# A change to a kernel

A Trainium2 kernel in raw Bass. Each change is traced through the code before it is run; then its result is given, and at the end why.

## The inputs

From the reference program:

~~~python
D_MODEL = 1024
BATCH = 1
SEQ = 2048
DEPTH = 2
CHUNK = 64
D_MIX = D_MODEL
HEAD_DIM = 64
ATT_WIDTH = D_MIX // 2
ATT_HEADS = ATT_WIDTH // HEAD_DIM
ATT_KV_HEADS = ATT_HEADS // 4
ATT_GROUP = ATT_HEADS // ATT_KV_HEADS
KV_WIDTH = ATT_KV_HEADS * HEAD_DIM
WINDOW = 128
WINDOW_CHUNKS = WINDOW // CHUNK
POOL_WIDTH = D_MIX // 4
POOL_WINDOWS = (2, 4, 8, 16)
POOL_GROUPS = len(POOL_WINDOWS)
POOL_GROUP_DIM = POOL_WIDTH // POOL_GROUPS
RET_WIDTH = D_MIX // 4
RET_HEADS = RET_WIDTH // HEAD_DIM
ROPE_BASE = 10000.0
IN_SIZES = (ATT_WIDTH, KV_WIDTH, KV_WIDTH, POOL_WIDTH, RET_WIDTH, RET_WIDTH, RET_WIDTH, RET_WIDTH)
D_IN = sum(IN_SIZES)
IN_SPLITS = [int(s) for s in np.cumsum(IN_SIZES)[:-1]]
N_EXPERTS = 32
N_EXPERT_GROUPS = 8
EXPERTS_PER_GROUP = N_EXPERTS // N_EXPERT_GROUPS
TOP_K = 2
D_EXPERT = D_MODEL // 2
EPS = 1e-6
kernel_name = "hybrid_swa_pool_retention_grouped_moe"
_drawn_inputs = setup_inputs
def setup_inputs(seed: int = 0) -> dict:
    key = jax.random.key(seed)
    ks = jax.random.split(key, 16)
    f32 = jnp.float32
    n = lambda k, shape, sc: jax.random.normal(k, shape, f32) * sc
    return {
        "x": n(ks[0], (BATCH, SEQ, D_MODEL), 1.0),
        "norm_mix": 1.0 + n(ks[1], (DEPTH, D_MODEL), 0.1),
        "w_in": n(ks[2], (DEPTH, D_MODEL, D_IN), D_MODEL ** -0.5),
        "q_norm": 1.0 + n(ks[3], (DEPTH, HEAD_DIM), 0.1),
        "k_norm": 1.0 + n(ks[4], (DEPTH, HEAD_DIM), 0.1),
        "sinks": n(ks[5], (DEPTH, ATT_HEADS), 0.5),
        "pool_w": n(ks[6], (DEPTH, POOL_GROUPS, POOL_GROUP_DIM, POOL_GROUP_DIM), POOL_GROUP_DIM ** -0.5),
        "pool_scale": 1.0 + n(ks[7], (DEPTH, POOL_WIDTH), 0.1),
        "w_out": n(ks[8], (DEPTH, D_MIX, D_MODEL), 0.5 * D_MIX ** -0.5),
        "norm_ffn": 1.0 + n(ks[9], (DEPTH, D_MODEL), 0.1),
        "router_w": n(ks[10], (D_MODEL, N_EXPERTS), D_MODEL ** -0.5),
        "router_b": n(ks[11], (N_EXPERTS,), 0.01),
        "w_gate": n(ks[12], (DEPTH, N_EXPERTS, D_MODEL, D_EXPERT), D_MODEL ** -0.5),
        "w_up": n(ks[13], (DEPTH, N_EXPERTS, D_MODEL, D_EXPERT), D_MODEL ** -0.5),
        "w_down": n(ks[14], (DEPTH, N_EXPERTS, D_EXPERT, D_MODEL), 0.5 * D_EXPERT ** -0.5),
    }
def setup_inputs(seed=0):
    import zlib
    import numpy as np
    out = dict(_drawn_inputs(seed))
    spreads = {}
    factors = {'sinks': 6.636}
    for name, (base, spread) in spreads.items():
        noise = np.random.default_rng([zlib.crc32(name.encode()), seed]).standard_normal(out[name].shape)
        drawn = base * np.exp(spread * noise) if base else spread * noise
        out[name] = __import__('jax').numpy.asarray(drawn.astype(out[name].dtype))
    for name, factor in factors.items():
        out[name] = (out[name] * factor).astype(out[name].dtype)
    return out
~~~

## The kernel

This version passes the check below. Parts that the changes do not touch are left out, as marked.

~~~python
from contextlib import ExitStack
import numpy as np
import concourse.bass as bass
from concourse import mybir
P = 128
SEQ, D, DEPTH = 2048, 1024, 2
TILES = SEQ // P
DC = D // P
DIN = 2048
HD = 64
QW, KVW, UW, RW = 512, 128, 256, 256
Q0, K0, V0 = 0, QW, QW + KVW
# ... lines 13 to 113 left out
    both = lambda a: np.concatenate([a, a], 1)[:, :, None]
# ... lines 115 to 127 left out
def program(nc, x, small, w_in, w_out, w_gate, w_up, w_down, consts_d, rot_d, pads_d, out):
# ... lines 129 to 134 left out
    with ExitStack() as ctx:
# ... lines 136 to 139 left out
        bank = [ctx.enter_context(nc.psum_tensor(f"bank{i}", [P, 512], F32)) for i in range(8)]
# ... lines 141 to 146 left out
        ident, before, ones, causal = (const(n) for n in ("ident", "before", "ones", "causal"))
# ... lines 148 to 249 left out
        sums_ready, pe_sumsq, row_norm = sem("sums_ready"), sem("pe_sumsq"), sem("row_norm")
# ... lines 251 to 266 left out
        sumsq_f, hT_ready = sem("sumsq_f"), sem("hT_ready")
# ... lines 268 to 272 left out
        pe_ykv, kvd_read, ysq_ready, z_ready = sem("pe_ykv"), sem("kvd_read"), sem("ysq_ready"), sem("z_ready")
# ... lines 274 to 358 left out
        def _(e):
# ... lines 360 to 362 left out
            for l in range(DEPTH):
# ... lines 364 to 408 left out
                def clear():
                    if l == 0:
                        wait_alone(e, x_adds, 1)
                        for k in range(-2, PADS // P):
                            e.dma_start(hrows[SEQ + k * P:SEQ + (k + 1) * P, :], h2n).then_inc(pad_rows, 16)
                            if k >= 0:
                                e.dma_start(out[SEQ + k * P:SEQ + (k + 1) * P, :], h2n).then_inc(pad_rows, 16)
                    e.dma_start(table.rearrange("(p n) k -> p (n k)", p=P),
                                pads_d.rearrange("(p n) k -> p (n k)", p=P)).then_inc(table_clear, 16)
                def store_made(i):
                    wait_alone(e, made_ready, l * 8 + i + 1)
                    k = (0, 1, 2, 1, 0, 2, 1, 2)[i]
                    e.dma_start(wt[i * P:i * P + P, :], made[k]).then_inc(made_stored[k], 16)
                def load_block(k):
                    j = k % 7
                    if k >= FACTORED_BLOCKS:
                        n, d = (k - FACTORED_BLOCKS) // 2, 4 * ((k - FACTORED_BLOCKS) % 2)
                    else:
                        n, d = 2 * (k // 7 % 2) + (j == 5), 4 * (j in (1, 5))
                    if k < FACTORED_BLOCKS and j in (2, 3, 4, 6):
                        i = k // 7 % 2 * 4 + {4: 0, 3: 1, 2: 2, 6: 3}[j]
                        src = wt[i * P:i * P + P, :]
                    else:
                        src = w_in[bass.ds(l, 1), n, :, d * 512:(d + 4) * 512].rearrange("o p c -> p (o c)")
                    e.dma_start(ring[k % SLOTS].rearrange("p d c -> p (d c)"), src).then_inc(ring_full[k % SLOTS], 16)
                def store_x(s, b):
                    t0 = l * TILES + s
                    wait_alone(e, x_new, t0 * 2)
                    e.dma_start(out[rows(s - 1), :], xr[1 - b]).then_inc(x_stored, 16)
                    if s < TILES - 1:
                        if s > 1:
                            wait_alone(e, h2T_ready, t0 - 1)
                        wait_alone(e, x_stored, t0 * 16)
                        for a in range(4):
                            e.dma_start(hq[32 * a:32 * a + 32, :].rearrange("p (g c) -> p g c", g=4),
                                        out[rows(s - 1), PIECE * a:PIECE * a + PIECE].rearrange("(g s) c -> s g c", g=4)).then_inc(hq_full, 16)
                def step(s, b, front, back, tail):
                    t0 = l * TILES + s
                    if s == TILES:
                        wait_alone(e, slots_written, (t0 - 2) * 32)
                        wait_alone(e, chosen_ready, l + 1)
                        chosen0 = e.value_load(chosen[0:1, 0:1], min_val=0, max_val=NE - 1)
                        e.dma_start(tab[:, 0, 0, :], table[bass.ds(e.snap(chosen0 * STRIDE), P), :]).then_inc(early_in, 16)
                        wait_alone(e, prod_done, (l + 1) * PRODS)
                        load_weights(chosen0, 0)
                        store_x(TILES - 1, 1 - b)
                    if s in FACTORED:
                        wait_alone(e, prod_done, prod_of(l, s, 0))
                        load_block((s - 2) * 7 + SLOTS)
                    if tail:
                        wait_alone(e, h2n_ready, t0 - 1)
                        if s == TILES:
                            wait_alone(e, rows0_in, h0 + 16)
                        e.dma_start(hrows[rows(s - 2), :], h2n if s <= TILES else hq).then_inc(h_stored, 16)
                    if front:
                        if tail:
                            wait_alone(e, rope_ready, t0 - 1)
                        e.dma_start(rt[b].rearrange("p n h d -> p (n h d)"), rot_d[rows(s), :]).then_inc(rt_full[b], 16)
                        if s == 0:
                            load_rest()
                            wait_alone(e, hT_ready, t0 + 2)
                            load_pieces(2)
                            for i in range(4):
                                store_made(i)
                            wait_alone(e, hT_ready, t0 + 3)
# ... lines 474 to 480 stand in the diff
                    if s == 1:
                        for k, n in enumerate((2, 3, 3)):
                            wait_alone(e, made_stored[k], (l + 1) * n * 16)
                        wait_alone(e, prod_done, whole_prod(l, 2, 1))
                        for k in range(SLOTS):
                            load_block(k)
                        wait_alone(e, prod_done, whole_prod(l, 2, 3))
                        load_x(xr[b], xr_full[b], s)
                    if s in FACTORED:
                        for j in range(1, 7):
                            wait_alone(e, prod_done, prod_of(l, s, j))
                            load_block((s - 2) * 7 + j + SLOTS)
                    if s == TILES - 2:
                        for n in range(2):
                            wait_alone(e, prod_done, whole_prod(l, TILES - 1, n))
                            for k in range(2):
                                load_block(FACTORED_BLOCKS + SLOTS + 2 * n + k)
# ... lines 498 to 503 stand in the diff
                    for g in range(2):
                        for k, w in enumerate((w_gate, w_up)):
                            src = w[bass.ds(l, 1), bass.ds(i, 1), :, :].rearrange("o u (p d) f -> p (o u d) f", d=DC)
                            e.dma_start(wexp[:, b, g, k * 2048:(k + 1) * 2048].rearrange("p (d f) -> p d f", d=4),
                                        src[:, 4 * g:4 * g + 4, :]).then_inc(w_full[g][b], 16)
                    if n is not None:
                        wait_alone(e, down_done, n + 1)
                    for k in range(2):
                        src = w_down[bass.ds(l, 1), bass.ds(i, 1), k * 256:(k + 1) * 256, :]
                        e.dma_start(wexp[:, b, 2, k * 2048:(k + 1) * 2048].rearrange("p (f c) -> p f c", f=2),
                                    src.rearrange("o u (f p) c -> p (o u f) c", p=P)).then_inc(w_full[2][b], 16)
                steps(e, step)
                def load_table(i, slot, full):
                    w, g = WIDTHS[i], GROUPS[i]
                    for a in range(4):
                        e.dma_start(tab[32 * a:32 * a + w // g, i, 0:g, :], table[bass.ds(slot, w), :].rearrange(
                            "(g s) c -> s g c", g=g)).then_inc(full, 16)
                    if BY_ROWS[i]:
                        e.dma_start(tab[:, i, GMAX - 1, :], table[bass.ds(slot, P), :]).then_inc(full, 16)
                def load_table0(slot):
                    e.dma_start(tab0[:, :], table[bass.ds(slot, P), :]).then_inc(tab0_in, 16)
                wait_alone(e, order_ready, l + 1)
                second = e.value_load(order[0:1, 1:2], min_val=0, max_val=NE - 1)
                wait_alone(e, slots_written, (l + 1) * TILES * 32)
                wait_alone(e, h_stored, (l + 1) * TILES * 16)
                load_table(1, e.snap(second * STRIDE), tab_full[1])
                load_weights(second, 1, h0 * 2 + 1)
                load_table0(e.snap(e.value_load(chosen[0:1, 0:1], min_val=0, max_val=NE - 1) * STRIDE))
                R = read_rounds(e, l)
                with e.Fori(0, R) as r:
                    h = e.snap(halves)
                    wait_alone(e, x_adds, h * 2 + 1)
                    def expert(i, half, b, w):
                        n = h * 2 + i
                        wait_alone(e, gu_done, n * 2 + 2)
                        if i == 0:
                            with e.If(r > 0):
                                first = e.value_load(order[0:1, 0:1], min_val=0, max_val=NE - 1)
                                load_table0(e.snap(first * STRIDE + r * w))
                                following = e.value_load(order[0:1, 1:2], min_val=0, max_val=NE - 1)
                                load_table(1, e.snap(following * STRIDE + r * WIDTHS[1]), tab_full[1])
                                load_weights(first, b, n)
                            return
                        if i < NE - 1:
                            following = e.value_load(order[0:1, i + 1:i + 2], min_val=0, max_val=NE - 1)
                            load_table(i + 1, e.snap(following * STRIDE + r * WIDTHS[i + 1]), tab_full[(i + 1) % 4])
                        if i == 1:
                            with e.If(r > 0):
                                load_weights(e.value_load(order[0:1, 1:2], min_val=0, max_val=NE - 1), b, n)
                        else:
                            load_weights(e.value_load(order[0:1, i:i + 1], min_val=0, max_val=NE - 1), b, n)
                    experts(expert)
                    e.reg_add(halves, halves, NE // 2)
            wait_alone(e, x_adds, e.snap(halves) * 2 + 1)
            e.wait_ge(x_stored, DEPTH * TILES * 16)
            e.wait_ge(h_stored, DEPTH * TILES * 16)
            e.wait_ge(table_clear, DEPTH * 16)
            e.wait_ge(pad_rows, PAD_STORES * 16)
        @block.gpsimd
        def _(e):
            e.memset(h2n, 0.0)
            for k in range(2):
                e.memset(v0w[k], 0.0)
            e.memset(kTr, 0.0)
            e.drain().then_inc(x_adds, 1)
# ... lines 569 to 584 left out
            for l in range(DEPTH):
                def step(s, b, front, back, tail):
                    t0 = l * TILES + s
                    o = 1 - b
                    if back:
# ... lines 590 to 593 left out
                    if front:
# ... lines 595 to 599 left out
                        if back:
# ... lines 601 to 615 left out
                        if back:
# ... lines 617 to 650 left out
                    if s == TILES:
                        wait_alone(e, early_in, (l + 1) * 16)
                        wait_alone(e, h_stored, (t0 - 2) * 16)
                        wait_alone(e, hT_ready, (l + 1) * TILES)
# ... lines 655 to 729 left out
        def _(e):
# ... lines 731 to 735 left out
            for l in range(DEPTH):
# ... lines 737 to 777 left out
                def step(s, b, front, back, tail):
# ... lines 779 to 809 left out
                    if back:
# ... lines 811 to 826 left out
                    if back:
# ... lines 828 to 864 left out
                    if tail and not back:
# ... lines 866 to 870 left out
                    if tail and not back:
# ... lines 872 to 876 left out
                    if front and s >= LATE:
                        u_in()
                    if back:
# ... lines 880 to 883 left out
                    if front and s < LATE:
                        u_in()
                    if tail and back and s != TILES:
# ... lines 887 to 891 left out
                    if back:
# ... lines 893 to 901 left out
                    if back:
# ... lines 903 to 973 left out
        def _(e):
# ... lines 975 to 1011 left out
            for l in range(DEPTH):
# ... lines 1013 to 1029 left out
                def turn_of(t):
# ... lines 1031 to 1037 left out
                    e.drain().then_inc(hT_ready, 1)
# ... lines 1039 to 1066 left out
                def qk_sums(s):
                    wait_columns(e.wait_ge, l, s, 0)
                    wait_columns(e.wait_ge, l, s, 1)
                    v.tensor_tensor(sq, rows_of(s)[:, 0:640], rows_of(s)[:, 0:640], ALU.mult)
                    e.drain()
                    v.tensor_reduce(stat[:, 52:62], sq.rearrange("p (h d) -> p h d", h=10), X, ALU.add)
                    e.drain()
                    if s >= LATE:
                        return
                    if s < 2:
                        rstd(stat[:, 52:62], (stat[:, 52:62], HD))
                        return
                    e.wait_ge(sumsq_2, l * TILES + s - 1)
                    rstd(stat[:, 52:63], (stat[:, 52:62], HD), (stat[:, 62:63], D))
                    v.tensor_scalar(stat[:, 1:2], stat[:, 62:63], -1.0, None, ALU.mult).then_inc(r2_ready, 1)
                    h2n_of(s - 1, stat[:, 62:63])
# ... lines 1083 to 1113 left out
                    else:
                        e.wait_ge(h_stored, (l * TILES + s - 1) * 16)
                    v.tensor_scalar(h2n, xr[(s - 1) % 2], factor, None, ALU.mult).then_inc(h2n_ready, 1)
                def norm_2(s):
                    e.wait_ge(sumsq_2, l * TILES + s)
                    rstd(stat[:, 5:6], (stat[:, 4:5], D))
                    v.tensor_scalar(stat[:, 1:2], stat[:, 5:6], -1.0, None, ALU.mult).then_inc(r2_ready, 1)
                    if s < TILES:
                        h2n_of(s, stat[:, 5:6])
                def add_blocks(s):
                    ahead = (s + 1) // 2 % 2
                    e.wait_ge(prod_done, whole_prod(l, 2, 3) if s == 1 else prod_of(l, s, 5))
                    first, second = by_d(blocks_12[ahead]), by_d(blocks_22[ahead])
                    v.tensor_tensor(sums_of[0], by_d(block_21), second, ALU.add)
                    v.tensor_tensor(sums_of[2], first[:, 0:4], by_d(block_21), ALU.subtract)
                    e.drain()
                    v.tensor_tensor(sums_of[1], sums_of[0], first[:, 0:4], ALU.subtract)
                    e.drain()
                    v.tensor_tensor(sums_of[3], first[:, 4:8], sums_of[1], ALU.subtract)
                    e.drain().then_inc(sums_ready, 1)
                def add_x(s, o, k):
                    e.wait_ge(pe_oproj, (l * TILES + s - 1) * 2 + k + 1)
                    if k == 0:
                        e.wait_ge(xr_full[o], half_count(l, s - 1, o))
                    cols = slice(512 * k, 512 * k + 512)
                    v.tensor_tensor(xr[o][:, cols], xr[o][:, cols], bIP[k][:, :], ALU.add).then_inc(x_new, 1)
                def step(s, b, front, back, tail):
                    t0 = l * TILES + s
                    o = 1 - b
                    def h2T_in():
                        if s < TILES:
                            e.wait_ge(hq_full, (l * (TILES - 2) + s - 1) * 64)
                            v.transpose(h2T.rearrange("p d (g n) -> p g d n", g=4), hq)
                        else:
                            e.wait_ge(pe_h2T, l * 2 + s - TILES + 1)
                            v.tensor_copy(h2T[:, 0:4], bA[:, :].rearrange("p (d n) -> p d n", d=4))
                        e.drain().then_inc(h2T_ready, 1)
                    if s == 0:
                        if l > 0:
                            v.tensor_copy(first_at[:, 0:1], tab[:, NE - 1, GMAX - 1, 0:1])
                            e.drain()
                            v.tensor_scalar(spots[0], const("entries"), first_at[:, 0:1], None, ALU.is_equal).then_inc(last_spots, 1)
                        e.wait_ge(gmix8_full, (l + 1) * 16)
                        e.wait_ge(pe_x0, l + 1)
                        v.tensor_tensor(by_d(whole_hT(0))[:, 4:8], bD[:, :].rearrange("p (d n) -> p d n", d=4),
                                        bc(gmix8[:, 4:8].unsqueeze(2), [P, 4, P]), ALU.mult)
                        e.drain().then_inc(hT_ready, 1)
                        begin_layer()
                        e.wait_ge(sumsq_f, l * TILES + 1)
                        rstd(stat[:, 0:1], (xss[:, 0:1], D))
                        e.nop().then_inc(row_norm, 1)
                        hT_of(1)
                        qk_sums(0)
                        qk_scaled(0)
                        for i in range(4):
                            make(i)
                        hT_of(2)
                        for i in range(4, 8):
                            make(i)
                        e.wait_ge(made_stored[1], (l + 1) * 48)
                        qkr_turn(0)
                        hT_of(3)
                    if s == 1:
                        for k, n in enumerate((2, 3, 3)):
                            e.wait_ge(made_stored[k], (l + 1) * n * 16)
# ... lines 1179 to 1185 stand in the diff
                    if back:
                        e.wait_ge(pe_scores, t0)
                        for k in range(2):
                            v.tensor_tensor(iT.rearrange("p (j a) n -> p a j n", a=2)[:, k],
                                            (bE, bF)[k][:, 0:256].rearrange("p (j n) -> p j n", j=2),
                                            bc(causal.unsqueeze(1), [P, 2, P]), ALU.mult)
                        e.drain().then_inc(inner_ready, 1)
                        if isinstance(s, int) and s == 1:
                            for k in range(2):
                                v.memset((bC, bD)[k][:, :].rearrange("p (g c n) -> p g c n", g=2, c=2)[:, :, 0, 64:128], -3e38)
                            e.drain()
                        for k in range(2):
                            v.tensor_reduce(stat[:, 8 + 4 * k:12 + 4 * k], (bC, bD)[k][:, :].rearrange("p (g n) -> p g n", g=4),
                                            X, ALU.max)
                        e.drain()
                        v.tensor_tensor(stat[:, 8:16], stat[:, 8:16], sink, ALU.max)
                        e.drain()
# ... lines 1203 to 1208 stand in the diff
                        else:
                            norm_2(TILES)
                            e.wait_ge(pe_numbers, l + 1)
                            spot(0)
                    if s == TILES:
                        add_x(TILES - 1, b, 1)
                    if back:
                        e.wait_ge(tanh_gate, t0)
                        v.scalar_tensor_tensor(out=sg, in0=eg, scalar=1.0, in1=rows_of(s - 1)[:, RG0:RG0 + RW],
                                               op0=ALU.add, op1=ALU.mult).then_inc(silu_ready, 1)
                        e.wait_ge(exp_done, t0)
                        v.tensor_tensor(stat[:, 24:32], stat[:, 24:32], stat[:, 40:48], ALU.add)
                        e.drain()
                        v.reciprocal(stat[:, 24:32], stat[:, 24:32])
                        e.drain()
                        v.tensor_tensor(pr.rearrange("p a g n -> p (a g) n"), pr.rearrange("p a g n -> p (a g) n"),
                                        bc(stat[:, 24:32].unsqueeze(2), [P, 8, P]), ALU.mult).then_inc(probs_ready, 1)
                    if front and back and s < LATE:
                        qk_scaled(s)
                    if back:
                        e.wait_ge(pe_ykv, t0)
                        v.tensor_tensor(kv, bB[:, 0:128].rearrange("p (j e) -> p j e", j=2), state[o], ALU.add)
                        e.drain().then_inc(kvd_read, 1)
                        v.tensor_tensor(state[b], kv, bc(const("gamma").unsqueeze(2), [P, 2, HD]), ALU.mult)
                    if s in FACTORED:
                        finish_columns(s, 1)
                    if back:
                        e.wait_ge(ysq_ready, t0)
                        v.tensor_reduce(stat[:, 48:52], ysq.rearrange("p a j e -> p (a j) e"), X, ALU.add)
                        e.drain()
                        if s + 3 < TILES:
                            e.wait_ge(pe_sumsq, l * (TILES - 1) + s + 3)
                            rstd(zrf, (stat[:, 48:52], HD), (bB[:, 256:260], D))
                        elif front and s >= LATE:
                            rstd(stat[:, 48:62], (stat[:, 48:62], HD))
                        else:
                            rstd(zr, (stat[:, 48:52], HD))
                        factors = stat[:, 48:52] if front and s >= LATE else zr
                        for k in range(2):
                            v.tensor_tensor(z[:, k], (bE, bF)[k][:, 256:384].rearrange("p (h e) -> p h e", h=2),
                                            bc(factors[:, 2 * k:2 * k + 2].unsqueeze(2), [P, 2, HD]), ALU.mult)
                        e.drain().then_inc(z_ready, 1)
                    if front and s >= LATE:
                        qk_scaled(s)
                    if s == TILES:
                        h2T_in()
                        norm_2(TILES - 1)
                    if tail and s < TILES:
                        route(l, s, b)
                    elif s > TILES:
                        pick_experts(l, s)
                    if s == TILES:
                        pick_experts(l, s)
                    if s in FACTORED:
                        finish_columns(s, 2)
                    if s > 0 and s + 3 < TILES:
                        norm_of(s + 3)
                    if back and tail and s < TILES - 1:
                        place(l, s, b)
                    if s > 0 and s + 3 < TILES:
                        turn_of(s + 3)
                    if back and s < TILES - 1:
                        add_x(s, o, 0)
                        if s == TILES - 2:
                            choose()
# ... lines 1274 to 1284 left out
                    elif tail and not back:
# ... lines 1286 to 1494 left out
        def _(e):
# ... lines 1496 to 1506 left out
            for l in range(DEPTH):
# ... lines 1508 to 1531 left out
                def step(s, b, front, back, tail):
# ... lines 1533 to 1535 left out
                    def whole(t, n, part=(0, DC)):
                        if part[0] == 0:
                            if 0 < t < WHOLE and n == 0:
                                e.wait_ge(hT_ready, l * TILES + t + 1)
                            if t == TILES - 1:
                                e.wait_ge(hT_ready, (l + 1) * TILES)
                                e.wait_ge(x_new, (t0 - 2) * 2 + n % 2 + 1)
                            elif n >= 2:
                                e.wait_ge(act_out, whole_out(l, t, n - 2))
                            elif t > 0:
                                e.wait_ge(act_out, whole_out(l, t - 1, n + 2))
                        hT = by_d(whole_hT(t))
                        for d in range(*part):
                            if t == 0 and n == 0 and d == 4:
                                e.wait_ge(hT_ready, l * TILES + 1)
                            if t == 0 and n == 0 and d < 4:
                                e.wait_ge(first_half, l * 4 + d + 1)
                            if t == 0 and n < 2 and d % 2 == 0:
                                e.wait_ge((win0_full, win1_full)[n][d // 2], (l + 1) * 16)
                            if t == 0 and n > 1 and d == 0:
                                e.wait_ge(win_full[n], (l + 1) * 16)
                            if t < WHOLE:
                                weights = win[:, n, d]
                            else:
                                k = FACTORED_BLOCKS + 2 * n + d // 4
                                if d % 4 == 0:
                                    e.wait_ge(ring_full[k % SLOTS], slot_full(l, k))
                                weights = ring[k % SLOTS][:, d % 4]
                            i = mm(bIP[n % 2][:, :], hT[:, d], weights, start=(d == 0), stop=(d == DC - 1))
                        if part[1] == DC:
                            i.then_inc(prod_done, 1)
                    def factor(j):
# ... lines 1568 to 1570 left out
                        if j == 0:
                            e.wait_ge(hT_ready, l * TILES + second + 1)
# ... lines 1573 to 1593 left out
                    def fill(u):
                        if s == 1:
                            whole(2, u // 2, (u % 2 * 4, u % 2 * 4 + 4))
                        if s in FACTORED and u < 7:
                            factor(u)
                        if s in (TILES - 2, TILES - 1) and u in (0, 2, 3, 6):
                            m = (0, 2, 3, 6).index(u)
                            whole(TILES - 1, 2 * (s - TILES + 2) + m // 2, (m % 2 * 4, m % 2 * 4 + 4))
                    def sumsq(t):
                        e.wait_ge(sumsq_f, l * TILES + t + 1)
                        e.wait_ge(hT_ready, l * TILES + t)
                        if back and s > 1:
                            e.wait_ge(kvd_read, t0 - 1)
                        for a in range(4):
                            i = mm(bB[32 * a:32 * a + 32, 256:260], const("fold"), xss, start=True, stop=True)
                        i.then_inc(pe_sumsq, 1)
# ... lines 1610 to 1620 left out
                    def rank(t0, bank=bE):
                        e.wait_ge(picks_ready, t0 - 1)
                        mm(bank[:, 384:416], before, pick, start=True, stop=True)
                        mm(bank[:, 416:448], ones, pick, start=True, stop=True).then_inc(pe_rank, 1)
                    def h2T_turn(o):
                        for d in range(DC):
                            dst = (bA, bB)[d // 4][:, (d % 4) * P:(d % 4) * P + P]
                            for a in range(4):
                                at = a * PIECE + d * 32
                                i = mm(dst[32 * a:32 * a + 32], xr[o][:, at:at + 32], ident, start=True, stop=True)
                        i.then_inc(pe_h2T, 1)
                    def project(t1, o, k, part):
                        for n in range(*part):
                            d = (4, 5, 0, 1, 2, 3, 6, 7)[n]
                            if n == 0:
                                e.wait_ge(wout_full, (l + 1) * 16)
                                wait_alone(e, pool_ready, t1)
                            if n == 2:
                                e.wait_ge(attn_ready, t1)
                            if n == 6:
                                e.wait_ge(ycT_ready, t1)
                            i = mm(bIP[k][:, :], dT[o][:, d - 4] if d in (4, 5) else mixT[:, d],
                                   wout[:, d, 512 * k:512 * k + 512], start=(n == 0), stop=(n == DC - 1))
                        if part[1] == DC:
                            i.then_inc(pe_oproj, 1)
                    def router_parts():
                        e.wait_ge(h2T_ready, t0 - 1)
                        if s >= TILES:
                            e.wait_ge(h2T_half, l * 2 + s - TILES + 1)
                        for d in range(DC):
                            i = mm(bA[32 * (d % 4):32 * (d % 4) + 32, 0:P], rw[:, d], h2T[:, d], start=(d < 4), stop=(d >= 4))
                        i.then_inc(pe_parts, 1)
                    def router_fold():
                        e.wait_ge(parts_read, t0 - 1)
                        mm(bA[:, 256:288], logits4, const("fold"), start=True, stop=True).then_inc(pe_router, 1)
                    if s == TILES:
                        e.wait_ge(act_out, whole_out(l, TILES - 1, 2))
                        project(t0 - 1, b, 0, (0, DC))
                        e.wait_ge(kvd_read, t0 - 1)
                        rank(t0 - 1, bA)
                        e.wait_ge(act_out, whole_out(l, TILES - 1, 3))
                    def banks_free():
                        if not first:
                            e.wait_ge(pT_ready, t0 - 1)
                            e.wait_ge(ycT_ready, t0 - 1)
                        if tail:
                            e.wait_ge(rank_read, t0 - 2 if s == TILES else t0 - 1)
                    if s == TILES:
                        banks_free()
                        e.wait_ge(qk_ready, t0)
                        for j in range(4):
                            tr(bC[:, j * P:(j + 1) * P], qn[:, j * P:(j + 1) * P])
                        for g in range(2):
                            tr(bD[:, g * P:(g + 1) * P], kn[:, g * P:(g + 1) * P])
                        e.wait_ge(rope_ready, t0)
                        for j in range(4):
                            i = tr(bE[:, j * P:(j + 1) * P], rk_last[:, j * P:(j + 1) * P])
                        i.then_inc(pe_qkrT, 1)
                    def fold(j):
                        e.wait_ge(par_full, (l + 1) * 16)
                        e.wait_ge(wout_full, (l + 1) * 16)
                        e.wait_ge(maps_ready, l + 1)
                        for k in range(2):
                            i = mm((bC, bD, bE, bF)[2 * j + k][:, :], pw[:, j], wout[:, 4 + j, 512 * k:512 * k + 512], start=True, stop=True)
                        i.then_inc(pe_fold, 1)
# ... lines 1686 to 1693 stand in the diff
                        whole(1, 1)
                        fold(0)
                        fold(1)
                        whole(1, 2)
                        u_turn()
                        whole(1, 3)
                        sumsq(3)
                    fill(0)
                    fill(1)
                    if s == TILES:
                        project(t0 - 1, b, 1, (0, 4))
                    if back:
                        if first:
                            e.wait_ge(uT_ready, t0)
                        if s == TILES:
                            e.wait_ge(last_turned, l + 1)
                        else:
                            banks_free()
                            e.wait_ge(qkr_turned, l * (TILES - 1) + s)
                        for g in range(2):
                            for c in range(2):
                                for a in range(2):
                                    ph = slice(64 * a, 64 * a + 64)
                                    q = qT[ph, c, g].rearrange("p j n -> p (j n)")
                                    at = (2 * g + c) * P
                                    dst = (bC, bD)[a]
                                    if c == 0:
                                        f = kTr[ph, g].rearrange("p c r n -> p (c r) n")
                                        keys = f[:, o:4 - o:3 - 2 * o]
                                    else:
                                        keys = kTr[ph, g, :, o]
                                    mm(dst[:, at:at + P].rearrange("p (c n) -> p c n", c=2), q, keys, start=True, stop=True)
                        if not first:
                            e.wait_ge(attn_ready, t0 - 1)
                            e.wait_ge(z_ready, t0 - 1)
                        for j in range(2):
                            for a in range(2):
                                ph = slice(64 * a, 64 * a + 64)
                                mm((bE, bF)[a][:, j * P:(j + 1) * P], rT[ph, 2 + j], rT[ph, j], start=True, stop=True)
                        for j in range(2):
                            for a in range(2):
                                ph = slice(64 * a, 64 * a + 64)
                                i = mm(y_at(a, j), rT[ph, j], state[o][ph, j], start=False, stop=False, skip_group_check=True)
                        i.then_inc(pe_scores, 1)
                    if s == TILES:
                        project(t0 - 1, b, 1, (4, DC))
                    if tail and not back:
                        e.wait_ge(x_new, (t0 - 1) * 2)
                        e.wait_ge(kvd_read, t0 - 1)
                        h2T_turn(b)
                        mm(bF[:, 0:P], ones, causal, start=True, stop=True).then_inc(pe_numbers, 1)
                    fill(2)
                    fill(3)
# ... lines 1747 to 1754 stand in the diff
                        for h in range(4):
                            ph = slice(64 * (h % 2), 64 * (h % 2) + 64)
                            mm(bB[ph, 64 * (h // 2):64 * (h // 2) + 64], keys_of[:, 64 * h:64 * h + 64],
                               rv[:, 64 * h:64 * h + 64], start=True, stop=True)
                        e.wait_ge(inner_ready, t0)
                        for a in range(2):
                            for j in range(2):
# ... lines 1762 to 1767 stand in the diff
                        router_fold()
                    if s == TILES:
                        for k in range(2):
                            e.wait_ge(x_new, (t0 - 2) * 2 + k + 1)
                            project(t0, o, k, (0, 2))
# ... lines 1773 to 1779 stand in the diff
                            e.wait_ge(uT_ready, t0 + 1)
                        for a in range(2):
                            for g in range(4):
                                i = tr((bC, bD)[a][:, g * P:(g + 1) * P], pr[:, a, g])
                        i.then_inc(pe_pT, 1)
                    fill(6)
                    if back:
                        e.wait_ge(pT_ready, t0)
                        e.wait_ge(vw_ready, t0)
                        e.wait_ge(z_ready, t0)
                        for g in range(2):
                            for c in range(2):
                                for a in range(2):
                                    ph = slice(64 * a, 64 * a + 64)
                                    val = (v0w[o] if c == 0 else rows_of(s - 1)[:, V0:V0 + KVW])[:, 64 * g:64 * g + 64]
                                    dst = bF[ph, :].rearrange("p (j n) -> p j n", j=4)[:, 2 * g:2 * g + 2, 64 * c:64 * c + 64]
                                    i = mm(dst, val, prT[:, a, 2 * g + c], start=True, stop=True)
                        i.then_inc(pe_pv, 1)
                        e.wait_ge(yc_ready, t0)
                        for j in range(2):
                            i = tr(bE[:, j * P:(j + 1) * P], yc[:, j * P:(j + 1) * P])
                        i.then_inc(pe_ycT, 1)
                    fill(7)
                    if back and s < TILES - 1:
                        for k in range(2):
                            if s == 1:
                                e.wait_ge(act_out, whole_out(l, 2, 2 + k))
                            elif s in FACTORED:
                                e.wait_ge(*((dve_out, dve_of(l, s, 2)) if k else (act_out, act_of(l, s, 3))))
                            else:
                                e.wait_ge(act_out, whole_out(l, TILES - 1, k))
                            project(t0, o, k, (0, DC))
                            if k == 0 and tail:
                                rank(t0)
                    elif s == TILES:
                        project(t0, o, 0, (2, 6))
                        router_parts()
                        project(t0, o, 0, (6, DC))
                        router_fold()
                        project(t0, o, 1, (2, DC))
                        rank(t0)
                    elif tail:
                        if not back:
                            rows_turn(e.snap(turns))
                            add_spots(0)
                            idle_products(7)
                            e.wait_ge(rank_read, t0 - 1)
                            rank(t0)
                            idle_products(4)
                            add_spots(1).then_inc(pe_rows0, 1)
                            idle_products(7)
                def rows_turn(turn):
                    wait_alone(e, rows0_in, turn * 16 + 16)
                    for d in range(DC):
                        dst = (bC, bIP1)[d // 4][:, d % 4 * P:d % 4 * P + P]
                        for a in range(4):
                            at = a * PIECE + d * 32
                            j = mm(dst[32 * a:32 * a + 32], rows0[:, at:at + 32], ident, start=(d % 4 == 0), stop=True,
                                   skip_group_check=True)
                    return j
                def add_spots(k):
                    e.wait_ge(columns_ready, l * 2 + k + 1)
                    e.wait_ge(spots_ready, l * 2 + k + 1)
                    for d in range(DC):
                        j = mm((bC, bIP1)[d // 4][:, d % 4 * P:d % 4 * P + P], by_column[k][:, d * P:d * P + P], spots[k], start=False, stop=True, skip_group_check=True)
# ... lines 1845 to 1928 left out
~~~

## The check

Each version is built for the chip and then run in the instruction-level simulator with its race detector on. The run must end, and the outputs must be finite and agree with the reference within bounds. A version can fail by a data race, a semaphore race, a deadlock, NaN or inf, wrong values, a read of memory that it has not written, or a refusal by the build. The simulator fills memory that was never written with NaN and refuses most reads of bytes that still belong to an earlier tile. The race detector takes semaphore waits and drains, with what follows from them, as order. Queue order serves between TensorE's matmuls and transposes, except in the row-tile case below; on another engine it does not order a compute instruction's write after an earlier compute instruction's read, whatever the distance. It also counts as data races, when nothing orders them, two engines on one PSUM bank and 32-partition quadrant, reads included; two matmuls from different row tiles of one tiling mode into one bank and quadrant; and two Pool instructions in which different Q7 cores both read or both write the same 16 partitions, the cores being counted from each operand's start partition. A wait on an engine's compute instruction covers its earlier compute instructions. Most reads of SBUF or PSUM bytes last written under another tensor's name are refused, padding included.

## Change 1, to the kernel above

~~~diff
--- before.py
+++ after.py
@@ -474,7 +474,6 @@
                             load_pieces(3)
                             for i in range(4, 8):
                                 store_made(i)
-                            clear()
                         if tail:
                             wait_alone(e, x_stored, (t0 - 1) * 16)
                             load_x(xr[b], xr_full[b], s)
@@ -498,6 +497,8 @@
                     if s + 4 < TILES:
                         wait_alone(e, hT_ready, t0 + 4)
                         load_pieces(s + 4)
+                    if s == 0:
+                        clear()
                     if back and s != TILES - 1:
                         store_x(s, b)
                 def load_weights(i, b, n=None):
@@ -1179,7 +1180,7 @@
                     if s == TILES:
                         add_x(TILES - 1, b, 0)
                         place(l, TILES - 1, o, bA)
-                    if front and back:
+                    if front and back and s > 1:
                         qk_sums(s)
                     if s in FACTORED:
                         finish_columns(s, 0)
@@ -1203,6 +1204,8 @@
                         v.tensor_scalar(stat[:, 16:24], stat[:, 8:16], -1.0, None, ALU.mult)
                         v.tensor_tensor(stat[:, 32:40], sink, stat[:, 8:16], ALU.subtract)
                         e.drain().then_inc(neg_max, 1)
+                    if s == 1:
+                        qk_sums(s)
                     if tail and s != TILES:
                         if back:
                             h2T_in()
@@ -1686,8 +1689,12 @@
                     if s == 0:
                         whole(0, 0)
                         whole(0, 1)
-                        sumsq(1)
-                        whole(0, 2)
+                        if l == 0:
+                            sumsq(1)
+                        whole(0, 2, (0, 4))
+                        if l > 0:
+                            sumsq(1)
+                        whole(0, 2, (4, DC))
                         whole(0, 3)
                         whole(1, 0)
                         sumsq(2)
@@ -1747,8 +1754,10 @@
                     fill(4)
                     if tail and s != TILES:
                         router_parts()
-                    if back and s + 3 < TILES:
+                    if 1 < s < TILES - 3:
                         sumsq(s + 3)
+                    if s == 1:
+                        e.wait_ge(hT_ready, l * TILES + 4)
                     if back:
                         rv = rows_of(s - 1)[:, RV0:RV0 + RW]
                         keys_of = rk_last[:, 256:512] if s == TILES else rk
@@ -1762,6 +1771,10 @@
                                 hh = 2 * j + a
                                 i = mm(y_at(a, j), iT[:, hh], rv[:, 64 * hh:64 * hh + 64], start=False, stop=True, skip_group_check=True)
                         i.then_inc(pe_ykv, 1)
+                    if s == 1:
+                        fill(5)
+                        e.wait_ge(kvd_read, t0)
+                        sumsq(4)
                     if front and back:
                         u_turn()
                     if tail and s != TILES:
@@ -1773,7 +1786,8 @@
                         e.wait_ge(rank_read, t0 - 1)
                         e.wait_ge(kvd_read, t0)
                         h2T_turn(b)
-                    fill(5)
+                    if s != 1:
+                        fill(5)
                     if back:
                         e.wait_ge(probs_ready, t0)
                         if front:
~~~

### Trace

1. The hunks, in order.
   - Sync queue, step 0: `clear()` leaves its place after `store_made(4..7)`. It touches h2n (read), the rows of the last two tiles and the pad rows of hrows, the pad rows of out, table, `pad_rows` and `table_clear`.
   - Sync queue, step 0: `clear()` now follows `load_pieces(s + 4)`.
   - Vector: `qk_sums(s)` is skipped at s = 1 in its old place.
   - Vector: `qk_sums(1)` runs after the `neg_max` increment. It touches sq, stat[52:62] and tile 1's rows.
   - TensorE, step 0: for l > 0, `sumsq(1)` moves between the halves of `whole(0, 2)`. It touches bB[256:260], `pe_sumsq` and bIP[0].
   - TensorE, step 1: `sumsq(4)` no longer runs before the key-value products; a bare wait on `hT_ready` replaces it.
   - TensorE, step 1: after `pe_ykv` come `fill(5)`, a wait `kvd_read >= t0`, then `sumsq(4)`.
   - TensorE: the old `fill(5)` is kept for every s but 1.

2. Can the later `clear()` hang? Before it stands `wait_alone(e, hT_ready, t0 + 4)`, which was already there. In step 0 Vector raises hT_ready once for tile 0, then in `hT_of(1)`, `hT_of(2)` and `hT_of(3)`, reaching l*16+4. `hT_of(3)` needs `made_stored[1]`, whose stores are queued earlier, in `store_made`. No printed step-0 line waits for `table_clear` or `pad_rows`. The wait inside, `x_adds >= 1`, is met by GpSimd's first drain.

3. Can h2n be overwritten while the pad stores read it? The first printed writer is `h2n_of(1)` from `qk_sums(2)`. It has a branch whose `else` waits for `h_stored`; the other branch is left out. A completion wait on `pad_rows` would have to be there, since the old place of `clear()` was also only an issue point. Moving the issue within step 0 does not alter how such a wait counts. In layer 1 only the table is cleared. The scatters into table are in left-out lines, and the first `place` call printed comes at a step with both `back` and `tail`, later than step 0.

4. Vector, `qk_sums(1)`. It waits for columns 0 and 1 of tile 1. TensorE produced them in step 0 by `whole(1, 0)` and `whole(1, 1)`, so no step-1 product is needed. For s < 2 the function ends with `rstd(stat[:, 52:62], ...)`, so no `r2_ready` is moved. Everything passed over uses stat[8:24] and stat[32:40]; nothing there reads stat[52:62].

   The drain carrying `neg_max` precedes the write of sq, and two drains stand around `reciprocal` before `qk_scaled(1)` reads the result. The Trainium skill warns that a same-engine dependency needs more than program order; these drains supply it. `qk_scaled(1)` still follows, so a release signal raised after it still covers the reads of the rows.

5. TensorE, step 0, l = 1. `whole(0, 2, (0, 4))` passes `part[0] == 0`, waits for `act_out` of n = 0, and takes d = 0..3 with start at d = 0. `whole(0, 2, (4, DC))` takes d = 4..7, stops at d = 7 and increments `prod_done` once, so the count is unchanged. Between them `sumsq(1)` writes bB, another bank than the open group in bIP[0]. The skill limits a first matmul's clearing to its own 2 KiB bank and quadrants, so the half sum survives.

6. Does `sumsq(1)` now wait on something that needs it? It stands behind `act_out` of tile 0, n = 0, and `win_full[2]`. ScalarE's row factor comes with `row_norm`, which Vector raises before `hT_of(1)`, so it needs no `pe_sumsq`. The sync queue calls `load_rest()` before its wait `hT_ready >= t0 + 2`, the one that needs `hT_of(1)`. The body of `load_rest` and the issuer of the n = 2 weights are left out; the printed order shows no cycle. `pe_sumsq` still counts tiles 1, 2, 3 in order.

7. TensorE, step 1, before the products. The removed `sumsq(4)` carried `sumsq_f >= l*16+5` and `hT_ready >= l*16+4`. The key-value products write bB[0:128] with start set. Who could still be reading bB? Vector's use of the step-0 sums for tiles 1 to 3 is ahead of the fourth `hT_ready`, and the added `e.wait_ge(hT_ready, l * TILES + 4)` keeps that order.

   rv, written as tile 0's columns, was already ordered by the `act_out` waits inside `whole(1, 0)` and `whole(1, 1)`. rk is behind `qkr_turned`, on which the scores waited. The lost `sumsq_f` wait is therefore not needed for these operands on the printed lines.

8. The moved `sumsq(4)`. Vector reads bB[0:128] for kv, then `e.drain().then_inc(kvd_read, 1)`. There is one increment per back step, 16 a layer, so step 1 of layer l gives l*16+1, equal to t0: 1 and 17. The wait is exact, and no TensorE write meets the kv read in bank bB. Vector next waits `pe_sumsq >= l*15+4`, which is `sumsq(4)` itself, and reads bB[256:260]. The next writer, `sumsq(5)` at s = 2, waits for hT_ready l*16+5, raised by `turn_of(4)` after that read. That closes both sides.

9. Is there a cycle through `kvd_read`? Vector reaches it at s = 1 after `pe_scores`, `tanh_gate`, `exp_done`, `qk_scaled(1)` and `pe_ykv`. TensorE has issued scores and ykv before waiting. The doubtful link is ScalarE: if the exponentials stood after `u_in()`, they would need `u_turn()`, which now follows the wait. ScalarE's `u_in()` for s < LATE comes after four `back` blocks, but their contents are left out. `inner_ready` and `neg_max` come early, so nothing printed puts the exponentials behind `u_in()`. No cycle is shown.

10. `fill(5)` at s = 1 is `whole(2, 2, (4, 8))`: no act_out wait, completing the group begun by `fill(4)`. `fill(6)` begins n = 3 afterwards, so `prod_done` keeps its order.

11. The range `1 < s < TILES - 3` gives s = 2..12, tiles 5..15; with tiles 1..3 in step 0 and 4 in step 1 that is 15 a layer, matching `l * (TILES - 1)`. At s = 2 the `kvd_read >= t0 - 1` wait inside `sumsq` is met by step 1.

12. Weighing. No fault follows from the printed lines. The riskiest new access is `sumsq(4)` writing bank bB right after Vector's kv read, closed by `e.wait_ge(kvd_read, t0)`; the ykv write is closed by the added hT_ready wait. The remaining risk is a hang through ScalarE's unprinted order. The forecast is a pass.

Verdict before the run: it passes the check (chance of passing: 79 in 100).

### Result

The version passed the check. It also gave the right result on a Trainium2 chip.

## Why change 1 passed

A near version failed with a data race:

~~~text
PsumBankConflict: PSUM bank conflict (core 0): PE WRITE(bank1) and the earlier DVE READ(bank1) both use PSUM bank 1, partitions 0-31, and nothing orders them: the earlier instruction is DVE instruction #84 and engine PE is only synchronized with DVE instructions through #83.
Prior Instruction I-14793 : DVE TensorScalarPtr wait:S[pe_sumsq]>=3 out=[dt.float32@newton_set:[[48, 128], [1, 4]]] in=[dt.float32@bank1_set+256:[[512, 128], [1, 4]], 0.0009765625, 0.000001] op0=AluOpType.mult reverse0=False op1=AluOpType.add reverse1=False apply_transpose=False is_tensor_scalar_addr=False is_scalar_tensor_tensor=False is_tensor_tensor_scan=False negate_second_output=False 
[cut]
~~~

From that version to this one:

~~~diff
--- before.py
+++ after.py
@@ -1757,4 +1757,6 @@
                     if 1 < s < TILES - 3:
                         sumsq(s + 3)
+                    if s == 1:
+                        e.wait_ge(hT_ready, l * TILES + 4)
                     if back:
                         rv = rows_of(s - 1)[:, RV0:RV0 + RW]
~~~

The weak place is the key-value products at step 1. They write bB[0:128] on every quadrant, while Vector may still read the sums in bB[256:260]: different columns of one bank. The message states the rule: a PSUM bank conflict on one bank and partitions, with nothing ordering the two. The skill's PSUM page says the same of the chip.

Before the change, `sumsq(4)` stood ahead of those products and brought `e.wait_ge(hT_ready, l * TILES + t)`, at least l*16+4. The change moves `sumsq(4)` behind them, and that wait goes with it. The added `e.wait_ge(hT_ready, l * TILES + 4)` puts it back. The fourth increment comes from tile 3's turn, after Vector has read tile 3's sum.

The near version lacks only this line. Its message names a Vector read of bank1 at +256 that waits for `S[pe_sumsq]>=3`: tile 3's sum in layer 0. The PE instruction is not named; it is likely the first key-value product. TensorE was ordered through Vector instruction #83 and the read is #84, which fits the wait on `qkr_turned`: `qkr_turn(0)` stands directly before `hT_of(3)`. The wait on `inner_ready` comes after these products, so it is too late.

Behind the products, `e.wait_ge(kvd_read, t0)` orders Vector's kv read before the moved `sumsq(4)`; dropping that line is not run.

The trace in hindsight. Step 7 decided it: it asked who could still be reading bB, named the sums of tiles 1 to 3, and closed with the added `hT_ready` wait. Step 8 closed the second access with `kvd_read` at 1 and 17, which recount correctly, as do step 11's 15 sums a layer. Step 9 miscounts: the printed lines show three `back` blocks ahead of ScalarE's `u_in()` for s < LATE, not four; its argument does not rest on the number. Step 8 passes over Vector's wait on `ysq_ready`, which stands between the kv read and the wait on `pe_sumsq`; its conclusion holds all the same.

Steps 3, 6 and 9 rested on left-out lines: the pad wait in `h2n_of`, `load_rest`, and ScalarE's order. Step 5's bank for bIP and step 7's placing of rv and rk rested on them too. The pass settles these doubts for the simulator, and the correct chip run shows that no hang came of them there.

To carry over. When a matmul that carries a semaphore wait is moved later, check which following writes to the same PSUM bank and quadrants relied on that wait, even at other columns, and find the line that still orders them after the other engine's reads.
